# A change to a kernel

A Trainium2 kernel in Tile. Each change is traced through the code before it is run; then its result is given, and at the end why.

## The inputs

From the reference program:

~~~python
D_MODEL = 1024
BATCH = 1
SEQ = 256
DEPTH = 1
HEAD_DIM = 64
FOX_HEADS = 8
NSA_HEADS = 8
NSA_KV_HEADS = 2
CMP_BLOCK = 32
CMP_STRIDE = 16
CMP_HIDDEN = 256
SLC_BLOCK = 64
SLC_TOPK = 16
WINDOW = 512
Q_BLOCK = 128
N_GROUPS = 4
EXPERTS_PER_GROUP = 4
N_EXPERTS = N_GROUPS * EXPERTS_PER_GROUP
TOP_K_IN_GROUP = 2
D_EXPERT = 512
RMS_EPS = 1e-6
NEG_INF = -1e30
FORCE_SCORE = 1e4
FOX_W = FOX_HEADS * HEAD_DIM
NSA_W = NSA_HEADS * HEAD_DIM
NSA_KV_W = NSA_KV_HEADS * HEAD_DIM
IN_COLS = (FOX_W, FOX_W, FOX_W, FOX_HEADS,
           NSA_W, NSA_KV_W, NSA_KV_W, NSA_KV_W, NSA_KV_W, NSA_KV_W, NSA_KV_W, 3 * NSA_HEADS,
           D_MODEL, D_MODEL)
D_IN = sum(IN_COLS)
kernel_name = "hybrid_fox_nsa_hiermoe_block"
_drawn_inputs = setup_inputs
def setup_inputs(seed: int = 0) -> dict:
    key = jax.random.key(seed)
    ks = jax.random.split(key, 26)
    L = DEPTH
    def nrm(k, shape, scale):
        return jax.random.normal(k, shape, jnp.float32) * scale
    def gain(k, shape):
        return 1.0 + 0.02 * jax.random.normal(k, shape, jnp.float32)
    cmp_in = CMP_BLOCK * HEAD_DIM
    return {
        "x": nrm(ks[0], (BATCH, SEQ, D_MODEL), 1.0),
        "norm_mix_g": gain(ks[1], (L, D_MODEL)),
        "w_in": nrm(ks[2], (L, D_MODEL, D_IN), D_MODEL ** -0.5),
        "b_forget": jnp.linspace(1.0, 6.0, FOX_HEADS, dtype=jnp.float32)[None, :] + nrm(ks[3], (L, FOX_HEADS), 0.1),
        "fox_q_g": gain(ks[4], (L, HEAD_DIM)),
        "fox_k_g": gain(ks[5], (L, HEAD_DIM)),
        "nsa_q_g": gain(ks[6], (L, HEAD_DIM)),
        "nsa_k_g": gain(ks[7], (L, HEAD_DIM)),
        "cmp_k_w1": nrm(ks[8], (L, cmp_in, CMP_HIDDEN), cmp_in ** -0.5),
        "cmp_k_w2": nrm(ks[9], (L, CMP_HIDDEN, HEAD_DIM), CMP_HIDDEN ** -0.5),
        "cmp_k_pos": nrm(ks[10], (L, CMP_BLOCK, HEAD_DIM), 0.1),
        "cmp_v_w1": nrm(ks[11], (L, cmp_in, CMP_HIDDEN), cmp_in ** -0.5),
        "cmp_v_w2": nrm(ks[12], (L, CMP_HIDDEN, HEAD_DIM), CMP_HIDDEN ** -0.5),
        "cmp_v_pos": nrm(ks[13], (L, CMP_BLOCK, HEAD_DIM), 0.1),
        "w_fox_up": nrm(ks[14], (L, FOX_W, D_MODEL), FOX_W ** -0.5),
        "w_nsa_up": nrm(ks[15], (L, NSA_W, D_MODEL), NSA_W ** -0.5),
        "w_out": nrm(ks[16], (L, D_MODEL, D_MODEL), D_MODEL ** -0.5),
        "norm_ffn_g": gain(ks[17], (L, D_MODEL)),
        "w_group": nrm(ks[18], (L, D_MODEL, N_GROUPS), D_MODEL ** -0.5),
        "b_group": nrm(ks[19], (L, N_GROUPS), 0.01),
        "w_router": nrm(ks[20], (L, D_MODEL, N_EXPERTS), D_MODEL ** -0.5),
        "b_router": nrm(ks[21], (L, N_EXPERTS), 0.01),
        "w_gate": nrm(ks[22], (L, N_EXPERTS, D_MODEL, D_EXPERT), D_MODEL ** -0.5),
        "w_up": nrm(ks[23], (L, N_EXPERTS, D_MODEL, D_EXPERT), D_MODEL ** -0.5),
        "w_down": nrm(ks[24], (L, N_EXPERTS, D_EXPERT, D_MODEL), D_EXPERT ** -0.5),
    }
def setup_inputs(seed=0):
    import zlib
    import numpy as np
    out = dict(_drawn_inputs(seed))
    spreads = {}
    factors = {'norm_mix_g': 5.052,
     'fox_q_g': 8.0,
     'fox_k_g': 8.0,
     'nsa_q_g': 8.0,
     'nsa_k_g': 8.0,
     'cmp_k_pos': 5.161,
     'b_group': 46.36,
     'b_router': 55.927,
     'cmp_v_pos': 8.0,
     'norm_ffn_g': 8.0}
    for name, (base, spread) in spreads.items():
        noise = np.random.default_rng([zlib.crc32(name.encode()), seed]).standard_normal(out[name].shape)
        drawn = base * np.exp(spread * noise) if base else spread * noise
        out[name] = __import__('jax').numpy.asarray(drawn.astype(out[name].dtype))
    for name, factor in factors.items():
        out[name] = (out[name] * factor).astype(out[name].dtype)
    return out
~~~

## The kernel

This version passes the check below. Parts that the changes do not touch are left out, as marked.

~~~python
from contextlib import ExitStack
import concourse.bass as bass
import concourse.tile as tile
from concourse import mybir
from concourse.masks import make_identity
from concourse._compat import with_exitstack
F32 = mybir.dt.float32
F32R = mybir.dt.float32r
BF16 = mybir.dt.bfloat16
I32 = mybir.dt.int32
AF = mybir.ActivationFunctionType
ALU = mybir.AluOpType
# ... lines 13 to 16 left out
S = 256
D = 1024
# ... lines 19 to 23 left out
C_FQ, C_FK, C_FV, C_FF, C_NQ, C_KC, C_KW, C_GA, C_GB = 0, 512, 1024, 1536, 1544, 2056, 2568, 2848, 3872
@with_exitstack
def block_kernel(ctx, tc, a, out, dbg=None):
    nc = tc.nc
    V, A, G, T = nc.vector, nc.scalar, nc.gpsimd, nc.tensor
    stages = [ctx.enter_context(ExitStack()) for _ in range(7)]
    keep = ctx.enter_context(tc.tile_pool(name="keep", bufs=1))
    ps = ctx.enter_context(tc.tile_pool(name="ps", bufs=1, space=PSUM))
    names = {"o": ["o0"], "tp": ["tp0", "tp1"], "s": ["s0", "s1"], "z": ["z0", "z1", "z2"]}
    mws = [ctx.enter_context(tc.tile_pool(name="mw0", bufs=1, side="right"))]
# ... lines 34 to 37 left out
    act0 = stages[6].enter_context(tc.tile_pool(name="act0", bufs=1, reuse_waits="tile"))
    late = stages[2].enter_context(tc.tile_pool(name="late", bufs=1, reuse_waits="tile"))
    at = stages[1].enter_context(tc.tile_pool(name="at", bufs=1, reuse_waits="tile"))
    wk = stages[1].enter_context(tc.tile_pool(name="wk", bufs=2, reuse_waits="tile"))
    def bank(shape, kind, dt=F32):
        tag = names[kind].pop(0)
        names[kind].append(tag)
        return ps.tile(shape, dt, name=tag, tag=tag)
    def bcast(ap, n):
        return bass.AP(tensor=ap.tensor, offset=ap.offset, ap=[[0, 128], [1, n]])
    x_all = keep.tile([128, 2, D], F32, name="x", tag="x")
    x_sb = [x_all[:, t] for t in range(2)]
    gmr = at.tile([16, 128], F32, name="gmr")
    ident = keep.tile([128, 128], F32, name="ident")
    dist = at.tile([128, 256], F32, name="dist")
    w_in = a["w_in"][0].rearrange("(k p) n -> p k n", p=128)
# ... lines 54 to 60 left out
    def add_slots(pool, n):
        for _ in range(n):
            slots_.append((pool, f"m{len(slots_)}"))
    def load_expert(i):
        pr, m, c, e = i // 12, i // 4 % 3, i // 2 % 2, i % 2
        j, fine = i - sum(l < i for l in LATE), False
        if i in LATE:
            w = (wk, rt, lw)[LATE.index(i)].tile([128, 4, 512], F32, name="wl", tag=("gh", "yy", "wl")[LATE.index(i)])
        else:
# ... lines 70 to 72 left out
            if j < FINE:
                first.append(w)
        src = a[("w_gate", "w_up", "w_down")[m]][0, 2 * pr + e].rearrange("(k p) n -> p k n", p=128)
        src = src[:, c * 4:c * 4 + 4] if m < 2 else src[:, :, c * 512:c * 512 + 512]
        if i >= 90:
            rest.append((w, src))
            parts = () if e == 0 else ((0, 2), (2, 4)) if i < 95 else ((0, 2), (2, 3), (3, 4))
            for k0, k1 in parts:
                for w_, src_ in rest:
                    nc.sync.dma_start(out=w_[:, k0:k1], in_=src_[:, k0:k1])
            if e == 1:
                rest.clear()
        else:
            for k0, k1 in ((0, 2), (2, 4)) if fine else ((0, 4),):
                nc.sync.dma_start(out=w[:, k0:k1], in_=src[:, k0:k1])
        tiles.setdefault((2 * pr + e, m), {})[c] = w
    def rsqrt(y, v, n, nm):
        u = at.tile([128, 32], F32, name="rs_u", bufs=2)
        P = v.shape[0]
        V.tensor_scalar(y.bitcast(I32), v.bitcast(I32), -0.5, float(0x5f3759df), op0=ALU.mult, op1=ALU.add)
        for _ in range(3):
            V.scalar_tensor_tensor(u[:P, :n], y, -0.5, y, op0=ALU.mult, op1=ALU.mult)
            V.tensor_tensor(u[:P, :n], u[:P, :n], v, op=ALU.mult)
            V.scalar_tensor_tensor(y, u[:P, :n], 1.5, y, op0=ALU.add, op1=ALU.mult)
    def rms_ops(r):
# ... lines 98 to 100 left out
        return [lambda: V.tensor_scalar(y.bitcast(I32), v.bitcast(I32), -0.5, float(0x5f3759df), op0=ALU.mult, op1=ALU.add),
                lambda: (nw[0](), V.tensor_scalar(v4, v, 0.25, None, op0=ALU.mult)), ny,
                lambda: (nw[1](), V.tensor_scalar(v16, v, 0.0625, None, op0=ALU.mult)), ny, nw[2], ny]
    def split(Ht, Lt, src, eng=None):
        A.activation(Ht, src, AF.Copy)
        (eng or V).tensor_tensor(Lt, src, Ht.bitcast(F32), op=ALU.subtract)
# ... lines 107 to 114 left out
    line = []
    done_ = {"load": 0, "hi": 0, "lo": 0, "half": 0}
    def next_of(what):
        i = done_[what]
        done_[what] += 1
        return line[i] if i < len(line) else None
    def load(n=1):
        for _ in range(n):
            P = next_of("load")
            if P:
                P["raw"] = raw_of()
                nc.sync.dma_start(out=P["raw"], in_=P["ap"])
    def hi():
        P = next_of("hi")
        if P:
            P["H"] = piece_of("wH")
            A.activation(P["H"], P["raw"], AF.Copy)
    def lo(eng=None):
        P = next_of("lo")
        if P:
            P["L"] = piece_of("wL")
            (eng or V).tensor_tensor(P["L"], P["raw"], P["H"].bitcast(F32), op=ALU.subtract)
    def go():
        i = done_["half"]
        done_["half"] += 1
# ... lines 140 to 146 stand in the diff
                if k0 == 0:
# ... lines 148 to 176 stand in the diff
    hH = [pool.tile([128, 4, S], F32R, name="hH", tag="hH") for pool in (act0, act)]
    hL = [pool.tile([128, 4, S], F32R, name="hL", tag="hL") for pool in (act0, act)]
    st = at.tile([128, 2, 5], F32, name="st")
    rstd = at.tile([128, 2], F32, name="rstd")
    nrstd = at.tile([128, 2], F32, name="nrstd")
    spare = [mws[0].tile([128, 2, D], F32, name=f"m{i}", tag=f"m{i}") for i in range(5)]
    cdup = spare[0][:, 1].rearrange("p (t a e d) -> p t a e d", t=2, a=4, e=2)
    kraw = at.tile([128, 2, 2, 2, 64], F32, name="kraw")
    kss = at.tile([128, 2, 2, 2], F32, name="kss")
    v_s = at.tile([128, 2, 128], F32, name="v_s")
    v_w = at.tile([128, 2, 128], F32, name="v_w")
    warmer = keep.tile([128, 256], BF16, name="warmer")
    cold = bank([128, 512], "z")
    with tc.manual_schedule():
        nc.sync.dma_start(out=x_sb[0], in_=a["x"][0, 0:128, :])
# ... lines 192 to 194 left out
        for k in range(0, 8, 2):
            r = raw_of()
            Ht = piece_of("wH")
            nc.sync.dma_start(out=r, in_=w_in[:, k:k + 2, C_KC:C_KC + 512])
            if k == 0:
                nc.sync.dma_start(out=x_sb[1], in_=a["x"][0, 128:256, :])
            WA.append((Ht, r))
        rawB = []
        for i in range(2):
            r = spare[2 + i].rearrange("p a n -> p (a n)")[:, 0:1152].rearrange("p (k n) -> p k n", k=4)
            for c0, c1, c in ((C_KW, C_KW + 280, 0), (C_FF, C_FF + 8, 280)):
                nc.sync.dma_start(out=r[:, :, c:c + c1 - c0], in_=w_in[:, 4 * i:4 * i + 4, c0:c1])
            rawB.append(r)
        make_identity(nc, ident)
# ... lines 209 to 239 left out
        def heat(n):
            for i in range(n):
                T.matmul(cold[:, 0:256], warmer[:, 0:128], warmer, start=True, stop=True, skip_group_check=True)
        heat(16)
        p = bank([128, 512], "o")
        T.transpose(p[:, :16], gmr, ident[:16, :16])
        A.activation(gT, p[:, :16], AF.Copy)
        hp = {}
        def flip(k):
            hp[k] = bank([128, 256], ("tp", "s")[k % 2])
            for t in range(2):
                T.transpose(hp[k][:, t * 128:t * 128 + 128], x_sb[t][:, k * 128:(k + 1) * 128], ident)
        pA = [bank([128, 512], "z") for t in range(2)]
        def norm(src, k, ts):
            A.activation(hH[k // 4][:, k % 4, ts], src, AF.Copy, scale=g_mix[:, k:k + 1])
            V.scalar_tensor_tensor(hL[k // 4][:, k % 4, ts], src, g_mix[:, k:k + 1], hH[k // 4][:, k % 4, ts].bitcast(F32), op0=ALU.mult, op1=ALU.subtract)
        def mmA(k, t):
            (Ht, _), Lt = WA[k // 2], LA[k // 2]
            ts = slice(t * 128, t * 128 + 128)
            T.matmul(pA[t], hH[k // 4][:, k % 4, ts], Ht[:, k % 2], start=(k == 0), stop=False)
            T.matmul(pA[t], hH[k // 4][:, k % 4, ts], Lt[:, k % 2], start=False, stop=False)
            T.matmul(pA[t], hL[k // 4][:, k % 4, ts], Ht[:, k % 2], start=False, stop=(k == 7))
        LA = [piece_of("wL")]
        tl = [slice(t * 128, t * 128 + 128) for t in range(2)]
        def flip1(t):
            h = [bank([128, 128], ("tp", "s")[k]) for k in range(2)]
            for k in range(2):
                T.transpose(h[k], x_sb[t][:, k * 128:(k + 1) * 128], ident)
# ... lines 268 to 270 left out
        for k in range(2):
            norm(h1[k], k, tl[0])
            split(WA[0][0][:, k], LA[0][:, k], WA[0][1][:, k])
        mmA(0, 0)
        A.activation(spare[0][:, 0], x_sb[0], AF.Square, accum_out=st[:, 0, 0:1])
# ... lines 276 to 288 left out
        for k in range(2, 8, 2):
            for kk in (k, k + 1):
                norm(hp[kk], kk, slice(0, 256))
# ... lines 292 to 294 left out
            LA.append(piece_of("wL"))
            for kk in range(2):
                split(Ht[:, kk], LA[k // 2][:, kk], r[:, kk])
                if k == 6:
                    steps(2 + 9 * kk)
            if k == 2:
                A.activation(spare[0][:, 0], x_sb[1], AF.Square, accum_out=st[:, 1, 0:1])
            if k == 4:
                rms = [lambda: [V.tensor_scalar(st[:, t, 0:1], st[:, t, 0:1], 1.0 / D, EPS, op0=ALU.mult, op1=ALU.add) for t in range(2)]]
                rms += [lambda f=f: [g() for g in f] for f in zip(*(rms_ops(st[:, t]) for t in range(2)))]
                rms += [lambda: V.tensor_scalar(rstd, st[:, :, 1], -0.125, None, op0=ALU.mult),
# ... lines 306 to 313 left out
        for t in range(2):
            p, rs1 = pA[t], rstd[:, t:t + 1]
            A.activation(cdup[:, t], p[:, 0:256].rearrange("p (a d) -> p a d", a=4)[:, :, None, :].to_broadcast([128, 4, 2, 64]), AF.Copy, scale=rs1)
            A.activation(kraw[:, 0, t], p[:, 256:384].rearrange("p (g d) -> p g d", g=2), AF.Copy, scale=rs1)
            A.activation(v_s[:, t], p[:, 384:512], AF.Copy, scale=rs1)
    identb = keep.tile([128, 128], BF16, name="identb")
    V.tensor_copy(identb, ident)
    cmask = at.tile([128, 256], F32, name="cmask")
    V.tensor_scalar(cmask, dist, 0.0, BIG, op0=ALU.is_lt, op1=ALU.mult)
    tri = at.tile([128, 128], F32, name="tri")
    V.tensor_scalar(tri, dist[:, 128:256], 0.0, None, op0=ALU.is_le)
    ones = at.tile([128, 128], F32, name="ones")
    V.memset(ones, 1.0)
    alibi = at.tile([128, 8, 256], BF16, name="alibi")
    far = wk.tile([128, 256], F32, name="far", tag="ob")
    G.tensor_tensor(far, dist, cmask, op=ALU.add)
# ... lines 330 to 332 left out
    V.tensor_scalar(mcmp, dcmp, 0.0, BIG, op0=ALU.is_lt, op1=ALU.mult)
# ... lines 334 to 339 left out
    V.tensor_scalar(selt, selv, 2.5, None, op0=ALU.is_lt)
# ... lines 341 to 343 left out
    for i in range(4):
        r = slice(32 * i, 32 * i + 32)
        V.tensor_tensor(sel[r, i % 2], selv[r], selt[r], op=ALU.mult)
    hmt = at.tile([128, 8], F32, name="hmt")
    V.tensor_scalar(hmt, hm, 15.5, None, op0=ALU.is_lt)
    V.tensor_scalar(hm, hm, -0.5, None, op0=ALU.is_gt)
    V.tensor_tensor(hm, hm, hmt, op=ALU.mult)
    if FULL < CAP:
        V.memset(slot[:, FULL:], -1.0)
    before = keep.tile([128, 128], BF16, name="before")
    V.tensor_scalar(before, pmc, 0.0, None, op0=ALU.is_gt)
    V.scalar_tensor_tensor(before, identb, -1000.0, before, op0=ALU.mult, op1=ALU.add)
    oneb = warmer[:, 0:128]
    half = keep.tile([128, 2, 3], F32, name="half")
    V.memset(half, 0.0)
    V.memset(half[0:64, 0], 1.0)
    V.memset(half[64:128, 1], 1.0)
    smT = at.tile([128, 36], F32, name="smT")
    p = bank([128, 512], "tp")
    T.transpose(p[:, :36], small, ident[:36, :36])
    V.tensor_copy(smT, p[:, :36])
    gk_fox, gk_nsa = smT[:, 33:34], smT[:, 35:36]
    gq = at.tile([128, 2], F32, name="gq")
# ... lines 367 to 379 stand in the diff
    nqT = at.tile([128, 4, S], F32, name="nqT")
# ... lines 381 to 387 stand in the diff
    order = [i for i in range(96) if i not in LATE]
    bg = []
    bg2 = []
    def spot(n=1):
        for _ in range(n):
            if bg or bg2:
                (bg or bg2).pop(0)()
    def qk_heads(qT, gain):
        st_ = {}
        def squares(t):
            st_["sq"] = wk.tile([128, 8, 64], F32, name="sqq", bufs=1)
            A.activation(st_["sq"], st_["raw"][t], AF.Square)
        def sums(t):
            V.tensor_reduce(st_["ss"][:, t], st_["sq"], axis=AX.X, op=ALU.add)
        def roots():
            ssf = st_["ss"].rearrange("p t h -> p (t h)")
            V.tensor_scalar(ssf, ssf, 1.0 / 64, EPS, op0=ALU.mult, op1=ALU.add)
            st_["rs"] = wk.tile([128, 2, 8], F32, name="qrs")
            rsqrt(st_["rs"].rearrange("p t h -> p (t h)"), ssf, 16, "q")
        def scaled(t):
            V.tensor_tensor(st_["raw"][t], st_["raw"][t], st_["rs"][:, t, :, None].to_broadcast([128, 8, 64]), op=ALU.mult)
        def turned(t):
            p = bank([128, 4, 128], "tp")
            for j in range(4):
                T.transpose(p[:, j], st_["raw"][t][:, 2 * j:2 * j + 2].rearrange("p a d -> p (a d)"), ident)
            A.activation(qT[:, :, t * 128:t * 128 + 128], p, AF.Copy, scale=gain)
        def done(t, p):
            if t == 0:
                st_["raw"] = [wk.tile([128, 8, 64], F32, name="qraw", bufs=2) for _ in range(2)]
                st_["ss"] = wk.tile([128, 16], F32, name="qss").rearrange("p (t h) -> p t h", t=2)
            A.activation(st_["raw"][t], p.rearrange("p (h d) -> p h d", h=8), AF.Copy, scale=rstd[:, t:t + 1])
            if t == 0:
                bg.append(lambda: squares(0))
            else:
                bg.extend([lambda: (sums(0), squares(1)), nothing, lambda: (sums(1), roots()), lambda: (scaled(0), scaled(1)), nothing,
                           lambda: turned(0), lambda: turned(1)])
        return done
# ... lines 425 to 449 stand in the diff
            for t, c in ((0, slice(0, 128)), (1, slice(128, 384))):
                for i in (1, 0):
                    r = slice(64 * i, 64 * i + 64)
                    T.matmul(ps_[i][:, c], nqT[r, pr, t * 128:t * 128 + 128], kSW[r, b, g, 0:128 * (t + 1)], start=True, stop=True)
        return dict(scores=scores, more=[[alibi[:, 2 * pr + i, 128:256], alibi[:, 2 * pr + i]] for i in range(2)],
                    gate=ng[:, :, 2 * pr:2 * pr + 2, 1 + b].rearrange("p t h -> p h t"),
                    vs=[[vb[:, k, g * 64:g * 64 + 64] for k in range(2)]] * 2, first=b == 0, cmp=pr if b else None, out=oB if b else None, pr=pr)
    def fox_unit(pr):
        def scores(ps_):
            for t, c in ((0, slice(0, 128)), (1, slice(128, 384))):
                n, ts = 128 * (t + 1), slice(t * 128, t * 128 + 128)
                rs_ = [(i, slice(64 * i, 64 * i + 64), 2 * pr + i) for i in (1, 0)]
                for i, r, h in rs_:
                    T.matmul(ps_[i][:, c], sel[r, 0, h:h + 1].to_broadcast([64, 128]), pbf[r, 0:n], start=True, stop=False)
                    T.matmul(ps_[i][:, c], pbf[r, ts], sel[r, 1, h:h + 1].to_broadcast([64, n]), start=False, stop=False)
                for i, r, h in rs_:
                    T.matmul(ps_[i][:, c], fqT[r, pr, ts], fkT[r, pr, 0:n], start=False, stop=True)
        return dict(scores=scores, more=[[cmask[:, 128:256], cmask]] * 2, gate=None,
                    vs=[[v_f[:, k, (2 * pr + i) * 64:(2 * pr + i) * 64 + 64] for k in range(2)] for i in range(2)], first=True, cmp=None, out=oA, pr=pr)
    cols = (slice(0, 128), slice(128, 384))
    obank = [None]
    def u_scores(u):
        ps_ = [bank([128, 512], "s") for i in range(2)]
        u["scores"](ps_)
        u["mx"] = wk.tile([128, 2, 2], F32, name="mx", bufs=4)
        u["sm"] = wk.tile([128, 2, 2], F32, name="sm", bufs=4)
        u["sc"] = [wk.tile([128, 384], F32, name="sc", bufs=4) for i in range(2)]
        for t in range(2):
            for i in (1, 0):
                V.tensor_tensor_reduce(u["sc"][i][:, cols[t]], ps_[i][:, cols[t]], u["more"][i][t], 1.0, BIG * 10, ALU.add, ALU.min, u["mx"][:, i, t:t + 1])
    def u_exps(u):
        for t in range(2):
            for i in (1, 0):
                sc = u["sc"][i][:, cols[t]]
                A.activation(sc, sc, AF.Exp, scale=-1.0, bias=u["mx"][:, i, t:t + 1], accum_out=u["sm"][:, i, t:t + 1])
# ... lines 485 to 492 left out
    def u_turn(u):
        u["PT"] = []
        for i in range(2):
            p = bank([128, 384], "tp")
            for j in range(3):
                T.transpose(p[:, 128 * j:128 * j + 128], u["sc"][i][:, 128 * j:128 * j + 128], ident)
            PT = wk.tile([128, 384], F32, name="PT", bufs=4)
            A.activation(PT, p, AF.Copy)
            u["PT"].append(PT)
    def u_av(u):
        if u["first"]:
            obank[0] = bank([128, 256], "o")
        o, last = obank[0], u["out"] is not None
        u["o"] = o
        for k, c, cs in ((0, slice(0, 256), slice(0, 256)), (1, slice(256, 384), slice(128, 256))):
            for i in (1, 0):
                T.matmul(o[64 * i:64 * i + 64, cs], u["vs"][i][k], u["PT"][i][:, c], start=(u["first"] and k == 0),
                         stop=(last and k == 1 and u["cmp"] is None), tile_position=(0, 64 * i), skip_group_check=True)
    def u_out(u):
        if u["out"] is None:
            return
        o = u["o"]
        if u["cmp"] is not None:
            T.matmul(o, vblk[:, 2 * u["pr"]:2 * u["pr"] + 2].rearrange("p a d -> p (a d)"), pcT, start=False, stop=True, skip_group_check=True)
        u["ob"] = wk.tile([128, S], F32, name="ob")
        A.activation(u["ob"], o, AF.Copy)
# ... lines 519 to 536 stand in the diff
        WO[i, c] = {"ap": wo[:, 2 * i:2 * i + 2, 512 * c:512 * c + 512]}
        line.append(WO[i, c])
    w1 = [a[nm][0].rearrange("(h j p) f -> p j h f", p=128, h=2) for nm in ("cmp_k_w1", "cmp_v_w1")]
    w1t = {}
    def load_w1(j):
        w1t[j] = []
        for kv in range(2):
            r = spare[(4, 1)[j // 2 % 2]][:, kv].rearrange("p (h j f) -> p h j f", h=2, j=2)
            for hf in range(2):
                nc.sync.dma_start(out=r[:, hf], in_=w1[kv][:, j:j + 2, hf])
            w1t[j].append(r)
    with tc.manual_schedule():
        load(2)
        load_w1(0)
        load(2)
        load_w1(2)
        pB = [bank([128, 512], "z") for t in range(2)]
        WB = []
        def splitB(i):
            Ht, Lt = piece_of("wH"), piece_of("wL")
            split(Ht[:, :, :288], Lt[:, :, :288], rawB[i // 2][:, i % 2 * 2:i % 2 * 2 + 2])
            WB.append((Ht, Lt))
        def mmB(i):
            for t in range(2):
                for k in (2 * i, 2 * i + 1):
                    Hk, Lk = (w[:, k % 2, :288] for w in WB[i])
                    ts = slice(t * 128, t * 128 + 128)
                    T.matmul(pB[t][:, :288], hH[k // 4][:, k % 4, ts], Hk, start=(k == 0), stop=False)
                    T.matmul(pB[t][:, :288], hH[k // 4][:, k % 4, ts], Lk, start=False, stop=False)
                    T.matmul(pB[t][:, :288], hL[k // 4][:, k % 4, ts], Hk, start=False, stop=(k == 7))
# ... lines 567 to 572 left out
        sqk = wk.tile([128, 8, 64], F32, name="sqq", bufs=1)
        def cdup_turn(i):
            p = bank([128, 2, 256], "tp")
            for j in range(2):
                for t in range(2):
                    T.transpose(p[:, j, t * 128:t * 128 + 128], cdup[:, t, 2 * i + j].rearrange("p a d -> p (a d)"), ident)
            return p
        def blocks(kv):
            for e in range(2):
                r = slice(64 * e, 64 * e + 64)
# ... lines 583 to 585 left out
                V.tensor_tensor(dst, src, posT[r, kv][:, None, None, :].to_broadcast([64, 2, 15, 16]), op=ALU.add)
        ph = bank([128, 512], "o")
        def mlp(j):
            for jj in range(2):
                for kv in (1, 0):
                    for hf in range(2):
                        o = 64 * hf + 32 * kv
                        T.matmul(ph[o:o + 32, 0:256], blkT[:, kv, hf * 8 + j + jj].rearrange("p g n -> p (g n)"), w1t[j][kv][:, hf, jj],
                                 start=(j + jj == 0), stop=(j + jj == 7), tile_position=(0, o), skip_group_check=True)
# ... lines 595 to 602 left out
        for i in range(2):
            A.activation(cT[:, 2 * i:2 * i + 2], pc[i], AF.Copy)
# ... lines 605 to 611 left out
        for t in range(2):
            p, rs1 = pB[t], rstd[:, t:t + 1]
            A.activation(kraw[:, 1, t], p[:, 0:128].rearrange("p (g d) -> p g d", g=2), AF.Copy, scale=rs1)
            A.activation(v_w[:, t], p[:, 128:256], AF.Copy, scale=rs1)
            A.activation(ngate[:, t], p[:, 256:280], AF.Exp, scale=nrstd[:, t:t + 1])
            V.scalar_tensor_tensor(ffr[:, t], p[:, 280:288], rs1, bfo, op0=ALU.mult, op1=ALU.add)
        fe = wk.tile([128, 16], F32, name="fe", bufs=1)
        gjunk = wk.tile([128, 1], F32, name="gjunk", bufs=1)
        fu = wk.tile([128, 16], F32, name="fu", bufs=1)
# ... lines 621 to 623 left out
        def kk_turn(b):
            p = bank([128, 2, 2, 128], "tp")
            for t in range(2):
                for g in range(2):
                    T.transpose(p[:, g, t], kdup[:, b * 4 + t * 2 + g].rearrange("p a d -> p (a d)"), ident)
            A.activation(kSW[:, b], p.rearrange("p g t k -> p g (t k)"), AF.Copy, scale=gk_nsa)
# ... lines 630 to 640 left out
        def k_sums():
            V.tensor_reduce(kssf, sqk, axis=AX.X, op=ALU.add)
            V.tensor_scalar(kssf, kssf, 1.0 / 64, EPS, op0=ALU.mult, op1=ALU.add)
        def k_scaled():
            for i in range(2):
                V.tensor_tensor(kdup[:, :, i], krf, krs[:, :, None].to_broadcast([128, 8, 64]), op=ALU.mult)
        def f_table():
            V.tensor_scalar(fu, fe, 1.0, None, op0=ALU.add)
            A.activation(fl, fu, AF.Ln)
            A.activation(gjunk, fl[:, 0:1], AF.Exp)
        def gates_():
            V.tensor_scalar(ngate, ngate, 1.0, None, op0=ALU.add)
            V.reciprocal(ngate, ngate)
        half_a(lambda: blocks(1))
        half_b(lambda: A.activation(sqk, krf, AF.Square), lambda: A.activation(fe, fe, AF.Exp))
# ... lines 656 to 664 left out
        half_a(spot)
        kk_turn(1)
        half_b(spot)
        mlp(4)
        half_a(spot, spot)
        mlp(6)
        hb = wk.tile([64, 256], F32, name="hb", tag="PT", bufs=4)
        A.activation(hb, ph[64:128, 0:256], AF.Copy)
        hs = wk.tile([64, 256], F32, name="hs", tag="PT", bufs=4)
        ge = wk.tile([64, 256], F32, name="ge", tag="PT", bufs=4)
        def gelu():
            V.tensor_tensor(hs, ph[0:64, 0:256], hb, op=ALU.add)
            V.tensor_tensor(ge, hs, hs, op=ALU.mult)
            V.tensor_scalar(ge, ge, 0.044715, 1.0, op0=ALU.mult, op1=ALU.add)
            V.tensor_tensor(ge, ge, hs, op=ALU.mult)
            A.activation(ge, ge, AF.Tanh, scale=0.7978845608028654)
        half_b(spot, gelu)
        half_a(spot)
        half_b(spot, spot, lambda: V.scalar_tensor_tensor(ge, ge, 1.0, hs, op0=ALU.add, op1=ALU.mult))
        hT = wk.tile([128, 2, 64], F32, name="hT", bufs=1)
        hTv = at.tile([128, 2, 2, 4, 16], F32, name="hTv")
        pw = {}
        def g_turn():
# ... lines 688 to 691 left out
            V.tensor_copy(hTv, hT[:, :, 32:64].rearrange("p f (g n) -> p f g n", g=2)[:, :, :, None, :].to_broadcast([128, 2, 2, 4, 16]))
        def c_in():
            p = pw[0] = bank([128, 512], "tp")
# ... lines 695 to 698 left out
            A.activation(ks_, p[0:32, 0:64], AF.Square, accum_out=kcst[:, 0:1])
        vblk = at.tile([128, 8, 64], F32, name="vblk", tag="kraw")
        kcst = wk.tile([32, 2], F32, name="kcst", bufs=1)
        kcn = wk.tile([32, 2, 64], F32, name="kcn", bufs=1)
        kcT = at.tile([128, 32], F32, name="kcT")
        scT = wk.tile([128, 2, 256], F32, name="sqq", bufs=1)
        s_c = at.tile([128, 2, 8, 16], F32, name="s_c", tag="hTv")
        scf = s_c.rearrange("p t h n -> p (t h) n")
        mc = wk.tile([128, 16], F32, name="mc", bufs=1)
        pcT = at.tile([128, S], F32, name="pcT", tag="dist")
        cum = wk.tile([128, 2, 8], F32, name="cum", bufs=1)
        cpart = at.tile([128, 2, 2, 64], BF16, name="cpart")
        pbf = at.tile([128, S], BF16, name="pbf")
        ks_ = wk.tile([32, 64], F32, name="kcs", bufs=1)
        def c_root():
            V.tensor_scalar(kcst[:, 0:1], kcst[:, 0:1], 1.0 / 64, EPS, op0=ALU.mult, op1=ALU.add)
            rsqrt(kcst[:, 1:2], kcst[:, 0:1], 1, "kc")
            V.tensor_scalar(kcn, pw[0][0:32, None, 0:64].to_broadcast([32, 2, 64]), kcst[:, 1:2], None, op0=ALU.mult)
            V.tensor_tensor(vblk, pw[0][:, None, 64:128].to_broadcast([128, 8, 64]), hm[:, :, None].to_broadcast([128, 8, 64]), op=ALU.mult)
        def c_turn():
            p = bank([128, 512], "tp")
            T.transpose(p[:, 0:32], kcn.rearrange("p a d -> p (a d)"), ident[:32, :32])
            V.tensor_scalar(kcT, p[:, 0:32], gk_nsa, None, op0=ALU.mult)
        def c_scores():
            p = bank([128, 2, 256], "tp")
            for qd in range(2):
                for i in (1, 0, 3, 2):
                    h = 4 * qd + i
                    r = slice(64 * (h % 2), 64 * (h % 2) + 64)
                    T.matmul(p[32 * i:32 * i + 32, qd], kcT[r], nqT[r, h // 2], start=True, stop=True, tile_position=(64 * (h % 2), 32 * i))
            A.activation(scT, p, AF.Copy)
        def c_bias():
            p = bank([128, 2, 2, 4, 2, 16], "tp")
            for qd in range(2):
                for t in range(2):
                    T.transpose(p[:, qd, t].rearrange("p i g n -> p (i g n)"), scT[:, qd, t * 128:t * 128 + 128], ident)
            for qd in range(2):
                V.tensor_tensor(s_c[:, :, 4 * qd:4 * qd + 4], p[:, qd, :, :, qd], alic[:, :, 4 * qd:4 * qd + 4], op=ALU.add)
        def c_exp():
            V.tensor_reduce(mc, scf, axis=AX.X, op=ALU.min)
            V.tensor_tensor(scf, scf, mc[:, :, None].to_broadcast([128, 16, 16]), op=ALU.subtract)
            A.activation(scf, scf, AF.Exp, scale=-1.0)
        def c_norm():
            V.tensor_reduce(mc, scf, axis=AX.X, op=ALU.add)
# ... lines 743 to 745 left out
            V.tensor_tensor(mct, mct, anyv[:, :, None].to_broadcast([128, 2, 8]), op=ALU.mult)
            V.tensor_tensor(scf, scf, mc[:, :, None].to_broadcast([128, 16, 16]), op=ALU.mult)
        def c_out():
            p = bank([128, 2, 128], "tp")
            for t in range(2):
                T.transpose(p[:, t], s_c[:, t].rearrange("p h n -> p (h n)"), ident)
            V.tensor_copy(pcT, p.rearrange("p t k -> p (t k)"))
        def f_log():
            V.scalar_tensor_tensor(fu, fu, -1.0, fe, op0=ALU.add, op1=ALU.subtract)
            V.tensor_tensor(fu, fl, fu, op=ALU.subtract)
            V.scalar_tensor_tensor(fl, ff2, 0.0, fu, op0=ALU.min, op1=ALU.subtract)
        def f_sum():
            p = bank([128, 512], "tp")
            T.matmul(p[:, 0:8], tri, fl[:, 0:8], start=True, stop=True)
            T.matmul(p[:, 8:16], ones, fl[:, 0:8], start=True, stop=False)
# ... lines 761 to 770 left out
        def f_turn():
            pb = bank([128, 2, 128], "tp", BF16)
# ... lines 773 to 775 left out
        bg[:] = [g_turn, c_in, c_root, nothing, c_turn, c_scores, c_bias, c_exp, c_norm, nothing, c_out] + bg
        bg2.extend([f_log, f_sum, nothing, f_turn])
# ... lines 778 to 780 left out
        for n in range(len(units) + 1):
# ... lines 782 to 793 left out
            spot()
# ... lines 795 to 797 left out
            spot()
# ... lines 799 to 811 left out
            spot()
# ... lines 813 to 818 left out
            spot()
            hi()
        assert len(bg) < 3 and not bg2, (len(bg), len(bg2))
        stages[1].close()
        mws.append(ctx.enter_context(tc.tile_pool(name="mw1", bufs=1, side="right", reuse_waits="tile")))
        add_slots(mws[1], NS[1])
        mixH = [pool.tile([128, 4, S], F32R, name="mixH", tag="hH") for pool in (act0, act)]
        mixL = [pool.tile([128, 4, S], F32R, name="mixL", tag="hL") for pool in (act0, act)]
        for i in range(8):
            go()
            lo()
            load()
            spot()
            go()
            hi()
            spot()
            if i < NS[1]:
                load_expert(order[EARLY])
                EARLY += 1
# ... lines 838 to 844 stand in the diff
    add_slots(mws[2], NS[2])
    rt = ctx.enter_context(tc.tile_pool(name="rt", bufs=1, side="right", reuse_waits="tile"))
    xm = x_sb
    def small_(shape, nm, dt=F32):
        return rt.tile(shape, dt, name=nm)
    xTt = rt.tile([128, 2, 8, 128], F32, name="xT", tag="yy")
    xT = [xTt[:, t] for t in range(2)]
    xH = [rt.tile([128, D], F32R, name="xH0")]
    xL = [rt.tile([128, D], F32R, name="xL0")]
    ssq = small_([128, 2, 4], "ssq")
    rs = small_([128, 2, 8], "rs")
    lg = small_([128, 2, 20], "lg")
    beat = small_([128, 2, 5, 4, 4], "beat")
    V.memset(beat, 0.0)
    cnt = small_([128, 2, 20], "cnt")
# ... lines 860 to 863 left out
    def onehot(d, t, e0, n):
        V.tensor_tensor(d[:, t].rearrange("p (e c) -> p e c", e=n), slot[:, None, :].to_broadcast([128, n, CAP]),
                        rank[t][:, e0:e0 + n, None].to_broadcast([128, n, CAP]), op=ALU.is_equal)
    def route_ops(t):
        l5, b = lg[:, t].rearrange("p (g e) -> p g e", e=4), beat[:, t]
        bf = b.rearrange("p g i j -> p g (i j)")
        def block(i, j, op):
            S2 = [128, 5, 2, 2]
            return lambda: V.tensor_tensor(b[:, :, i:i + 2, j:j + 2], l5[:, :, None, j:j + 2].to_broadcast(S2),
                                           l5[:, :, i:i + 2, None].to_broadcast(S2), op=op)
# ... lines 874 to 876 left out
        return [lambda: V.scalar_tensor_tensor(lg[:, t], ros[t][:, 0:20], rs[:, t, 1:2], brt, op0=ALU.mult, op1=ALU.add),
                block(2, 0, ALU.is_ge), pairs(1, 0, ALU.is_ge), block(0, 2, ALU.is_gt), pairs(0, 1, ALU.is_gt),
                lambda: V.tensor_reduce(cnt[:, t], b.rearrange("p g i j -> p (g i) j"), axis=AX.X, op=ALU.add),
                lambda: V.tensor_scalar(ohg[:, t], cnt[:, t, 0:4], 0.5, None, op0=ALU.is_lt),
                lambda: V.scalar_tensor_tensor(Cm[:, t], cnt[:, t, 4:20].rearrange("p (g e) -> p g e", e=4), 1.5,
                                               ohg[:, t, :, None].to_broadcast([128, 4, 4]), op0=ALU.is_lt, op1=ALU.mult)]
    def flip4(t, c):
        p = bank([128, 4, 128], "tp")
        for j in range(4):
            T.transpose(p[:, j], xm[t][:, (4 * c + j) * 128:(4 * c + j) * 128 + 128], ident)
        return p
    def flip2(i):
        p = bank([128, 2, 128], "tp")
        for j in range(2):
            T.transpose(p[:, j], xm[1][:, (2 * i + j) * 128:(2 * i + j) * 128 + 128], ident)
        A.activation(xT[1][:, 2 * i:2 * i + 2], p, AF.Copy)
    def logits(t, k0, k1):
        for k in range(k0, k1):
            T.matmul(ros[t][:, 0:20], xT[t][:, k], wr[:, k], start=(k == 0), stop=(k == 7))
    def square(t, c0, c1, i):
        A.activation(junk[:, c0 % 512:c0 % 512 + c1 - c0], xm[t][:, c0:c1], AF.Square, accum_out=ssq[:, t, i:i + 1])
    py = [bank([128, 512], "s") for t in range(2)]
    pz = [bank([128, 512], "z") for i in range(3)]
    def zpart(t, c0, c1):
        return pz[0][:, c0:c1] if t == 0 else pz[1 + c0 // 256][:, c0 % 256:c0 % 256 + c1 - c0]
    def evac(t, c0, c1):
        src = zpart(t, c0 - 512, c1 - 512) if c0 >= 512 else py[t]
        V.scalar_tensor_tensor(xm[t][:, c0:c1], src, 0.5, x_sb[t][:, c0:c1], op0=ALU.mult, op1=ALU.add)
    def more_slots(i, *ended):
        for j in ended:
            stages[j].close()
        mws.append(ctx.enter_context(tc.tile_pool(name=f"mw{i}", bufs=1, side="right", reuse_waits="tile")))
        add_slots(mws[i], NS[i])
    def piece(i, c):
        r = raw_of()
        nc.sync.dma_start(out=r, in_=wo[:, 2 * i:2 * i + 2, 512 * c:512 * c + 512])
        Ht = piece_of("wH")
        Lt = piece_of("wL")
        split(Ht, Lt, r)
        WO[i, c] = {"H": Ht, "L": Lt}
    def mm(i, c, t, c0=0, c1=512):
        if c and t == 1 and c1 - c0 > 256:
            return mm(i, c, t, 0, 256), mm(i, c, t, 256, 512)
        for k in (2 * i, 2 * i + 1):
            Hk, Lk = (WO[i, c][w][:, k % 2, c0:c1] for w in "HL")
            ts = slice(t * 128, t * 128 + 128)
            o = zpart(t, c0, c1) if c else py[t]
            T.matmul(o, mixH[k // 4][:, k % 4, ts], Hk, start=(k == 0), stop=False, skip_group_check=True)
            T.matmul(o, mixH[k // 4][:, k % 4, ts], Lk, start=False, stop=False, skip_group_check=True)
            T.matmul(o, mixL[k // 4][:, k % 4, ts], Hk, start=False, stop=(k == 7), skip_group_check=True)
# ... lines 927 to 932 stand in the diff
    for i in (2, 3):
        piece(i, 0)
        for t in range(2):
            mm(i, 0, t)
    for t in range(2):
        evac(t, 0, 512)
    for i in (2, 3):
        piece(i, 1)
    ros = [bank([128, 40], nm) for nm in ("o", "s")]
    rank = [r[:, 20:36] for r in ros]
    junk = bank([128, 512], "s")
    names["s"].reverse()
    more_slots(4, 5)
    more_slots(5, 3, 4)
    lw_ = ctx.enter_context(ExitStack())
    lw = lw_.enter_context(tc.tile_pool(name="lw", bufs=1, side="right", reuse_waits="tile"))
    p = flip4(0, 0)
    A.activation(xT[0][:, 0:4], p, AF.Copy)
    p = flip4(1, 0)
    A.activation(xT[1][:, 0:4], p, AF.Copy)
    for t in range(2):
        square(t, 0, 512, 0)
    A.activation(xH[0][:, 0:512], xm[0][:, 0:512], AF.Copy)
    V.tensor_tensor(xL[0][:, 0:512], xm[0][:, 0:512], xH[0][:, 0:512].bitcast(F32), op=ALU.subtract)
    mm(2, 1, 0)
    mm(3, 1, 0)
# ... lines 959 to 961 left out
    for t in range(2):
        V.tensor_scalar(rs[:, t, 5:6], ssq[:, t, 0:1], 1.0 / D, EPS, op0=ALU.mult, op1=ALU.add)
    mm(2, 1, 1, 0, 256)
    mm(3, 1, 1, 0, 256)
    p = flip4(0, 1)
    mm(2, 1, 1, 256, 512)
    A.activation(xT[0][:, 4:8], p, AF.Copy)
    logits(0, 4, 8)
    mm(3, 1, 1, 256, 512)
# ... lines 971 to 973 left out
    A.activation(xH[0][:, 512:], xm[0][:, 512:], AF.Copy)
    V.tensor_tensor(xL[0][:, 512:], xm[0][:, 512:], xH[0][:, 512:].bitcast(F32), op=ALU.subtract)
    V.scalar_tensor_tensor(rs[:, 0, 0:1], ssq[:, 0, 1:2], 1.0 / D, rs[:, 0, 5:6], op0=ALU.mult, op1=ALU.add)
# ... lines 977 to 979 left out
    with tc.manual_schedule():
        def root_ops(t, i):
            v, y, u, q = (rs[:, t, j:j + 1] for j in range(4))
            return [lambda: A.activation(q, ssq[:, t, i:i + 1], AF.Sqrt, scale=1.0 / D, bias=rs[:, t, 5:6]),
# ... lines 984 to 993 left out
        V.scalar_tensor_tensor(rs[:, 1, 5:6], ssq[:, 1, 1:2], 1.0 / D, rs[:, 1, 5:6], op0=ALU.mult, op1=ALU.add)
# ... lines 995 to 997 left out
        def keep_warm(n):
            for i in range(n):
                T.matmul(warm[:, 0:256], identb, warmer, start=True, stop=True, skip_group_check=True)
# ... lines 1001 to 1004 left out
        V.scalar_tensor_tensor(rs[:, 1, 0:1], ssq[:, 1, 2:3], 1.0 / D, rs[:, 1, 5:6], op0=ALU.mult, op1=ALU.add)
# ... lines 1006 to 1008 left out
        wk = ctx.enter_context(tc.tile_pool(name="wk2", bufs=1, reuse_waits="tile"))
        for i in LATE[:2]:
            load_expert(i)
        slots_.append((keep, "x"))
        xH.append(act.tile([128, D], F32R, name="xH1"))
        xL.append(act.tile([128, D], F32R, name="xL1"))
        A.activation(xH[1], xm[1], AF.Copy)
# ... lines 1016 to 1019 left out
        Sr = wk.tile([128, 2, 4 * CAP], F32R, name="one4")
# ... lines 1021 to 1023 left out
        for c in (slice(0, 512), slice(512, 1024)):
            V.tensor_tensor(xL[1][:, c], xm[1][:, c], xH[1][:, c].bitcast(F32), op=ALU.subtract)
        xg = wk.tile([128, 8, 256], F32, name="xg")
        parts = [((0,), "s"), ((1,), "tp"), ((2, 3), "tp"), ((4, 5), "z"), ((6, 7), "z")]
        gp = [bank([128, len(ks), 256], nm) for ks, nm in parts]
        def gmm(i, t):
            ks = parts[i][0]
            for j, k in enumerate(ks):
                cs = slice(k * 128, k * 128 + 128)
                T.matmul(gp[i][:, j], xH[t][:, cs], Sr[:, t], start=(t == 0 and j == 0), stop=False, skip_group_check=True)
                T.matmul(gp[i][:, j], xL[t][:, cs], Sr[:, t], start=False, stop=(t == 1), skip_group_check=True)
# ... lines 1035 to 1048 left out
        for i, (ks, _) in enumerate(parts):
            gmm(i, 1)
            for j, k in enumerate(ks):
                if i % 2 == 0:
                    V.tensor_scalar(xg[:, k], gp[i][:, j], g_ffn[:, k:k + 1], None, op0=ALU.mult)
                else:
                    A.activation(xg[:, k], gp[i][:, j], AF.Copy, scale=g_ffn[:, k:k + 1])
# ... lines 1056 to 1068 left out
    V.tensor_reduce(gm, gl, axis=AX.X, op=ALU.max)
    pc_ = bank([128, 16], "tp")
# ... lines 1071 to 1073 left out
    V.tensor_reduce(most, pc_, axis=AX.X, op=ALU.max)
# ... lines 1075 to 1077 left out
    V.tensor_tensor(ge_, gl, gm[:, :, None].to_broadcast(B4), op=ALU.subtract)
# ... lines 1079 to 1084 left out
    V.tensor_reduce(em, ein, axis=AX.X, op=ALU.max)
# ... lines 1086 to 1095 left out
    V.tensor_reduce(gs, ge_, axis=AX.X, op=ALU.add)
    V.tensor_tensor(ws, ws, gs, op=ALU.mult)
# ... lines 1098 to 1111 left out
    def gather(q):
# ... lines 1113 to 1116 left out
        for k in range(0, 8, 2):
            p = bank([128, 2, 256], "tp")
            for j in range(2):
                cs = slice((k + j) * 128, (k + j) * 128 + 128)
# ... lines 1121 to 1152 left out
    def scatter(yHL, ST, c0, n, first=False, stop=False):
# ... lines 1154 to 1163 left out
    def down(pr, f, p, c0, n=512, both=(0, 1)):
# ... lines 1165 to 1175 left out
    def expert_pair(pr, pend):
# ... lines 1177 to 1209 left out
        for c0 in (0, 512):
# ... lines 1211 to 1218 left out
        if pr == 0:
            lw_.close()
            wk1.append(ctx.enter_context(tc.tile_pool(name="wk3", bufs=1, side="right", reuse_waits="tile")))
# ... lines 1222 to 1229 left out
        A.activation(sg, pg, AF.Silu, scale=c[:, 1:2])
# ... lines 1231 to 1252 left out
        def leave(t, c0, n, more=None, eng=None):
# ... lines 1254 to 1297 left out
    with tc.If(n_most > FULL):
# ... lines 1299 to 1311 left out
        with tc.For_i(0, 16, 1) as e:
# ... lines 1313 to 1324 left out
            for t in range(2):
                ts = slice(t * 128, t * 128 + 128)
# ... lines 1327 to 1336 left out
                for hf in range(2):
                    cs = slice(hf * 512, hf * 512 + 512)
# ... lines 1339 to 1362 left out
~~~

## The check

Each version is built for the chip and then run in the instruction-level simulator with its race detector on. The run must end, and the outputs must be finite and agree with the reference within bounds. A version can fail by a data race, a semaphore race, a deadlock, NaN or inf, wrong values, a read of memory that it has not written, or a refusal by the build. The simulator fills memory that was never written with NaN and refuses most reads of bytes that still belong to an earlier tile. Tile gives a tile its slot at its first write; tiles of one tag take their slots in the order in which the code first writes them, while other ready work may be reordered; a deadlock over slots is found when the kernel is built.

## Change 1, to the kernel above

~~~diff
--- before.py
+++ after.py
@@ -140,7 +140,7 @@
         if i < 2 * len(line):
             P = line[i // 2]
             P["mm"](i % 2, P)
-    def row_chunk(c0, done):
+    def row_chunk(ap, K, lH, lL, done):
         p = []
         def mm(k0):
             def f(t, P):
@@ -148,29 +148,11 @@
                     p.append(bank([128, 512], "z"))
                 ts = slice(t * 128, t * 128 + 128)
                 for k in (k0, k0 + 1):
-                    T.matmul(p[t], hH[k // 4][:, k % 4, ts], P["H"][:, k - k0], start=(k == 0), stop=False)
-                    T.matmul(p[t], hH[k // 4][:, k % 4, ts], P["L"][:, k - k0], start=False, stop=False)
-                    T.matmul(p[t], hL[k // 4][:, k % 4, ts], P["H"][:, k - k0], start=False, stop=(k == 7))
-                if k0 == 6:
+                    T.matmul(p[t], lH[k // 4][:, k % 4, ts], P["H"][:, k - k0], start=(k == 0), stop=False)
+                    T.matmul(p[t], lH[k // 4][:, k % 4, ts], P["L"][:, k - k0], start=False, stop=False)
+                    T.matmul(p[t], lL[k // 4][:, k % 4, ts], P["H"][:, k - k0], start=False, stop=(k == K - 1))
+                if k0 == K - 2:
                     done(t, p[t])
-            return f
-        for k0 in range(0, 8, 2):
-            line.append({"ap": w_in[:, k0:k0 + 2, c0:c0 + 512], "mm": mm(k0)})
-    def col_chunk(ap, K, rH, rL, done):
-        p = []
-        def mm(k0):
-            def f(jj, P):
-                if k0 == 0:
-                    p.append(bank([128, 2, 256], "z"))
-                for k in (k0, k0 + 1):
-                    for j in (2 * jj, 2 * jj + 1):
-                        o = p[jj][:, j % 2]
-                        cs = slice(j * 128, j * 128 + 128)
-                        T.matmul(o, P["H"][:, k - k0, cs], rH[k // 4][:, k % 4], start=(k == 0 and j % 2 == 0), stop=False, skip_group_check=True)
-                        T.matmul(o, P["H"][:, k - k0, cs], rL[k // 4][:, k % 4], start=False, stop=False, skip_group_check=True)
-                        T.matmul(o, P["L"][:, k - k0, cs], rH[k // 4][:, k % 4], start=False, stop=(k == K - 1), skip_group_check=True)
-                if k0 == K - 2:
-                    done(jj, p[jj])
             return f
         for k0 in range(0, K, 2):
             line.append({"ap": ap[:, k0:k0 + 2], "mm": mm(k0)})
@@ -367,13 +349,8 @@
     V.tensor_scalar(gq, smT[:, 32:36:2], -0.125, None, op0=ALU.mult)
     gq_fox, gq_nsa = gq[:, 0:1], gq[:, 1:2]
     posT = smT[:, 0:32].rearrange("p (k j) -> p k j", k=2)
-    dg = wk.tile([128, 2, 128], F32, name="dg", tag="ob")
-    for t in range(2):
-        V.tensor_scalar(dg[:, t], ident, rstd[:, t:t + 1], None, op0=ALU.mult)
-    p = bank([128, 256], "tp")
-    T.matmul(p, ones, dg.rearrange("p t k -> p (t k)"), start=True, stop=True)
-    rb = late.tile([128, 256], F32, name="rb")
-    A.activation(rb, p, AF.Copy)
+    hrstd = at.tile([128, 2], F32, name="hrstd")
+    V.tensor_scalar(hrstd, rstd, 0.5, None, op0=ALU.mult)
     ngate = at.tile([128, 2, 24], F32, name="ngate")
     ffr = at.tile([128, 2, 8], F32, name="ffr")
     ng = ngate.rearrange("p t (h b) -> p t h b", b=3)
@@ -381,7 +358,7 @@
     fqT = at.tile([128, 4, S], F32, name="fqT", tag="e3")
     fkT = at.tile([128, 4, S], F32, name="fkT", tag="e2")
     v_f = at.tile([128, 2, 512], F32, name="v_f")
-    tg = [late.tile([128, 8, S], F32, name=f"tg{i}") for i in range(2)]
+    tg = [late.tile([128, 2, D], F32, name=f"tg{i}") for i in range(2)]
     oA = [late.tile([128, 4, S], F32R, name=f"oA{i}") for i in range(2)]
     oB = [late.tile([128, 4, S], F32R, name=f"oB{i}") for i in range(2)]
     kSW = at.tile([128, 2, 2, 256], F32, name="kSW")
@@ -425,25 +402,26 @@
     def nothing():
         pass
     def gate_done(i, hf):
-        def done(jj, p):
-            g_ = tg[i][:, 4 * hf + 2 * jj:4 * hf + 2 * jj + 2]
-            V.tensor_tensor(g_, p, rb[:, None, :].to_broadcast([128, 2, S]), op=ALU.mult)
-            bg.append(lambda: A.activation(g_, g_, AF.Tanh, scale=0.5))
+        def done(t, p):
+            A.activation(tg[i][:, t, 512 * hf:512 * hf + 512], p, AF.Tanh, scale=hrstd[:, t:t + 1])
         return done
     def fv_done(t, p):
         A.activation(v_f[:, t], p, AF.Copy, scale=rstd[:, t:t + 1])
-    def gate_chunk(i, hf):
-        c0 = (C_GA, C_GB)[i] + 512 * hf
-        col_chunk(w_in[:, :, c0:c0 + 512], 8, hH, hL, gate_done(i, hf))
     def up_done(i, hf):
-        def done(jj, p):
-            c = slice(4 * hf + 2 * jj, 4 * hf + 2 * jj + 2)
-            m = tg[i][:, c]
+        def done(t, p):
+            c = slice(512 * hf, 512 * hf + 512)
+            m = tg[i][:, t, c]
             V.scalar_tensor_tensor(m, m, 1.0, p, op0=ALU.add, op1=ALU.mult)
             if i == 0:
-                V.tensor_tensor(m, m, tg[1][:, c], op=ALU.add)
-                split(mixH[hf][:, 2 * jj:2 * jj + 2], mixL[hf][:, 2 * jj:2 * jj + 2], m)
+                V.tensor_tensor(m, m, tg[1][:, t, c], op=ALU.add)
+                bg.extend([nothing, lambda: mix_turn(hf, t)])
         return done
+    def mix_turn(hf, t):
+        p = bank([128, 4, 128], "tp")
+        for j in range(4):
+            T.transpose(p[:, j], tg[0][:, t, 512 * hf + 128 * j:512 * hf + 128 * j + 128], ident)
+        ts = slice(t * 128, t * 128 + 128)
+        split(mixH[hf][:, :, ts], mixL[hf][:, :, ts], p)
     def nsa_unit(pr, b):
         g, vb = pr // 2, (v_s, v_w)[b]
         def scores(ps_):
@@ -519,18 +497,13 @@
     def u_parts(u):
         if u["out"] is not None:
             split(u["out"][0][:, u["pr"]], u["out"][1][:, u["pr"]], u["ob"])
-    row_chunk(C_NQ, qk_heads(nqT, gq_nsa))
-    row_chunk(C_FQ, qk_heads(fqT, gq_fox))
-    gate_chunk(0, 0)
-    row_chunk(C_FK, qk_heads(fkT, gk_fox))
-    row_chunk(C_FV, fv_done)
-    gate_chunk(0, 1)
-    gate_chunk(1, 0)
-    gate_chunk(1, 1)
+    for c0, done in ((C_NQ, qk_heads(nqT, gq_nsa)), (C_FQ, qk_heads(fqT, gq_fox)), (C_GA, gate_done(0, 0)), (C_FK, qk_heads(fkT, gk_fox)),
+                     (C_FV, fv_done), (C_GA + 512, gate_done(0, 1)), (C_GB, gate_done(1, 0)), (C_GB + 512, gate_done(1, 1))):
+        row_chunk(w_in[:, :, c0:c0 + 512], 8, hH, hL, done)
     for i, nm, oX in ((1, "w_nsa_up", oB), (0, "w_fox_up", oA)):
         for hf in range(2):
             wu = a[nm][0].rearrange("(k p) n -> p k n", p=128)
-            col_chunk(wu[:, :, 512 * hf:512 * hf + 512], 4, oX[0:1], oX[1:2], up_done(i, hf))
+            row_chunk(wu[:, :, 512 * hf:512 * hf + 512], 4, oX[0:1], oX[1:2], up_done(i, hf))
     wo = a["w_out"][0].rearrange("(k p) n -> p k n", p=128)
     WO = {}
     for i, c in ((0, 0), (1, 0), (0, 1), (1, 1)):
@@ -838,7 +811,7 @@
         V.tensor_tensor(wr, wr, g_ffn[:, :, None].to_broadcast([128, 8, 20]), op=ALU.mult)
         G.tensor_scalar(wr, wr, -0.5, None, op0=ALU.mult)
     root = late.tile([128, 1], F32, name="root")
-    A.activation(root, tg[1][:, 7, 0:1], AF.Square)
+    A.activation(root, tg[1][:, 1, D - 1:D], AF.Square)
     A.activation(root, root, AF.Sqrt)
     stages[2].close()
     mws.append(ctx.enter_context(tc.tile_pool(name="mw2", bufs=1, side="right", reuse_waits="tile")))
@@ -927,6 +900,7 @@
     for i, c in ((0, 0), (1, 0), (0, 1), (1, 1)):
         for t in range(2):
             mm(i, c, t)
+            spot()
         lo()
         hi()
     more_slots(3, 6)
~~~

### Trace

1. The hunks in order:
   - `row_chunk` gains `ap, K, lH, lL`, and `col_chunk` goes. PSUM tag group "z" now holds [128,512] outputs with tokens on partitions.
   - `dg`, the "tp" matmul and `rb` (1 KiB in `late`) go. `hrstd` [128,2] enters `at`.
   - `tg` becomes [128,2,D], still 8 KiB per partition each.
   - `gate_done` does its Tanh straight from PSUM.
   - `up_done` works on token rows and queues `mix_turn`, which uses a "tp" bank and writes `mixH`/`mixL`.
   - The chunk list is rewritten in the same order.
   - `root` reads `tg[1][:, 1, D-1:D]`.
   - A `spot()` enters the loop of `mm` over `w_out`.

2. Are the shapes of the new `row_chunk` legal? For an input chunk K=8, so k0=0,2,4,6. The stationary operand is `lH[k // 4][:, k % 4, ts]`, 128 by 128. The moving operand is `P["H"][:, k - k0]`, 512 wide. The output is 512 fp32, or 2048 bytes, exactly one bank. For an up chunk K=4, so `oX[0:1]` is indexed only at 0, `start` falls at k=0 and `stop` at k=3. Each group owns its bank with one start, as the Trainium skill's PSUM page requires of a first matmul. Shapes and flags hold.

3. Gate values. Formerly p was multiplied by `rb`, which was `rstd` spread over the token columns, then Tanh with scale 0.5. Now tokens are the partitions, and `hrstd` = 0.5·rstd is a [128,1] scale per t. The two are equal. `hrstd` is written by `V.tensor_scalar(hrstd, rstd, 0.5, ...)` before the chunks are queued. It lives in `at`, which closes at `stages[1].close()`, so whether every gate half precedes that close depends on the count in step 4.

4. Counting halves: 8 input chunks × 4 pieces = 32 pieces, or 64 halves. The 4 up chunks × 2 pieces give 8 pieces, or halves 64 to 79. The four WO pieces carry no "mm" key, so `go()` may be called at most 80 times; fewer would leave an up chunk undone. The final `for i in range(8)` calls `go()` twice, which is 16. The up halves are therefore exactly those of the final loop, and all gate halves precede the close. Step 3 closes.

5. `up_done` and `mix_turn`. For i=1, `tg[1]` takes (tanh+1)·up. For i=0, `tg[0]` takes the same and adds `tg[1][:, t, c]`. Each V instruction has at most one PSUM input. `mix_turn` transposes four 128×128 blocks into p[:, j], which are features 512hf+128j on partitions, and `split` writes them to `mixH[hf][:, :, ts]`. That matches `mixH[k // 4][:, k % 4, ts]` in `mm`. The lambda closes over the parameters `hf` and `t`, so no late-binding fault arises. The layout is right.

6. When does each `mix_turn` run? At the loop's start `len(bg) < 3` and `bg2` is empty, by the assert. Two spots per trip make ten spots over i=0..4, so `bg` is empty by i=5.
   - i=5: half 74 queues [nothing, mix(0,0)] and a spot pops nothing. Half 75 queues [nothing, mix(0,1)] and a spot pops mix(0,0).
   - i=6: halves 76 and 77 are the k0=0 pieces of the last chunk and queue nothing. The spots pop nothing, then mix(0,1).
   - i=7: half 78 queues [nothing, mix(1,0)], popping nothing. Half 79 queues [nothing, mix(1,1)], popping mix(1,0).
   - Left in `bg`: nothing, mix(1,1).

7. Where does mix(1,1) go? The lines after the loop are the `wr` products, `root`, then `stages[2].close()`; none calls `spot`. The new `spot()` runs after `mm(0,0,0)` and pops nothing; after `mm(0,0,1)` it pops mix(1,1). `mixH[1]` is first needed at i=2, k=4, in the later loop `for i in (2, 3)`, so the consumer is late enough.

8. Is the source still live there? `tg = [late.tile([128, 2, D], ...)]`, and `late` was entered on `stages[2]`. `stages[2].close()` has already ended that pool when the transposes of `tg[0][:, 1, 512:]` are issued. The close is followed by `mws.append(... "mw2" ... side="right", reuse_waits="tile")`, `add_slots(mws[2], NS[2])` and the `rt` pool, which are opened on the space given back.

9. Does a new tile take those bytes before the read? `V.memset(beat, 0.0)` writes an `rt` tile before the `mm` loop in code order. `late` held `tg` at 2×8 KiB and four `oA`/`oB` at 4 KiB, 32 KiB in all, besides the small `root`. `rt` holds `xT` at 8 KiB and `xH0`, `xL0` at 4 KiB each plus small tiles, and mw2 adds its slots. The values of `NS[2]` and the base addresses are in left-out lines, so which byte collides cannot be fixed. The read of an ended pool's tile is certain in any case.

10. Could Tile hold the release until the late reader? Releases depend on all accessors, and a new tile could then wait for the transposes. Those need `tg[0]`, `ident` and a "tp" bank, and no cycle shows in the printed lines. That would let the version pass if accesses after the pool's exit counted. Nothing printed keeps `late` open, though: its close stands before the access.

11. Other places: `root` reads `tg[1]` before the close, and column D-1 of t=1 was written by the last gate. Removing `dg` only removes one user of tag "ob". Fewer `bg` items make the assert easier. `mixH` takes its `hH` slots after half 63, the last reader of `hH`. The "tp" bank in `mix_turn` is a group that `py` and `pz` do not use. These hold.

12. Weighing: the arithmetic and layout are sound. The one fault is the leftover `mix_turn(1, 1)`, which reads `tg[0]` after its pool has ended and its space has been offered to `mw2` and `rt`. It occurs on every schedule. The forecast is a refused read of memory that no longer belongs to that tile. A refusal at build, or a pass through a delayed release, remains possible.

Verdict before the run: it reads memory that it has not written, or goes out of bounds (chance of passing: 24 in 100).

### Result

The version passed the check. It also gave the right result on a Trainium2 chip.

## Why change 1 passed

A near version read memory that it had not written, or went out of bounds:

~~~text
RuntimeError: Attempt to read data for sbuf tensor mixH_2008 (id: 325) accessed memory that's potentially conflicting with
  - hH_97 (line 159, id: 12)
~~~

From that version to this one:

~~~diff
--- before.py
+++ after.py
@@ -901,4 +901,5 @@
         for t in range(2):
             mm(i, c, t)
+            spot()
         lo()
         hi()
~~~

The change moves the writing of `mixH`/`mixL` out of `up_done` into queued work: `bg.extend([nothing, lambda: mix_turn(hf, t)])`. The riskiest point is whether that queue empties in time. By hand count, the `for i in range(8)` loop's two spots per trip leave `nothing` and `mix_turn(1, 1)` after half 79, and no printed line pops them before the `w_out` products.

The added `spot()` closes this. It pops `nothing` after `mm(0, 0, 0)` and `mix_turn(1, 1)` after `mm(0, 0, 1)`. The first reader of those columns is `mm(2, 0, 1)`, at k=4, in `for i in (2, 3)`.

The near version lacks only that line. There `mixH[1]` gets columns 0:128 from `mix_turn(1, 0)`, while 128:256 keep the bytes of the earlier tile of tag "hH". The message says this: a read of `mixH_2008` conflicts with `hH_97`. That the pair is `mixH[1]` and `hH[1]` is likely; the message gives no index.

The late transposes still read `tg[0]` after `stages[2].close()`. Tile's rule is that a tile's release depends on all its accessors, later ones included; the run agrees, but whether a later tile overlaps those bytes is not shown.

The trace in hindsight. Step 8 went wrong, and steps 9 and 12 built on it. It took `stages[2].close()` as the end of the right to read `tg[0]`, and step 9 called "the read of an ended pool's tile" "certain in any case". A tile's release depends on all its accessors, and a later tile on those bytes waits for that release, here with `reuse_waits="tile"` on `mw2` and `rt`. Step 10 stated this rule, found no cycle, then dropped it because the close stands earlier in the code.

In Tile, the closing of a pool's context gives its space to later pools, but a later tile on those bytes still waits for the old tile's accessors. `mix_turn` reads `tg[0]` after the close in code order, but it is itself one of the accessors waited for. Steps 6 and 7 had the deciding count right: `nothing`, then `mix_turn(1, 1)`, popped before `mixH[1]` is read. Step 12 should have rested on them. No second fault was named.

To carry over. When a change defers writes to a queue, count queued entries against pops up to the first reader. Judge a read after a pool's close by Tile's release rule, under which the release waits for every accessor, not by where the close stands.
